# Second-level Winograd split of the P2 product in the MLP up-projection, with precomputed activation operands in DRAM

A Trainium2 kernel in Tile, reviewed for correctness before it was run.

## The reference

~~~python
import jax, jax.numpy as jnp
from jax import lax
import numpy as np
D_MODEL = 1024
BATCH = 1
SEQ = 1024
DEPTH = 1
HEAD_DIM = 64
A_Q_HEADS = 8
A_KV_HEADS = 2
A_GROUP = A_Q_HEADS // A_KV_HEADS
A_WINDOW = 128
B_HEADS = 8
B_BRANCHES = ((128, 1), (512, 4), (2048, 16))
ROT_DIM = HEAD_DIM // 4
ROPE_THETA = 500000.0
D_FF = 4 * D_MODEL
A_Q_W = A_Q_HEADS * HEAD_DIM
A_KV_W = A_KV_HEADS * HEAD_DIM
B_W = B_HEADS * HEAD_DIM
MIX_W = A_Q_W + B_W
IN_W = A_Q_W + 2 * A_KV_W + 3 * B_W
N_MOD = 6
BLOCK = 128
EPS = 1e-6
NEG_INF = -1e30
kernel_name = 'hybrid_swa_sink_dilated_sqrelu_block'
def rms_norm(x, g):
    xf = x.astype(jnp.float32)
    y = xf * lax.rsqrt(jnp.mean(xf * xf, axis=-1, keepdims=True) + EPS)
    return (y * g.astype(jnp.float32)).astype(x.dtype)
def partial_rope(x, cos, sin):
    half = ROT_DIM // 2
    x1 = x[..., :half].astype(jnp.float32)
    x2 = x[..., half:ROT_DIM].astype(jnp.float32)
    rot = jnp.concatenate([x1 * cos - x2 * sin, x2 * cos + x1 * sin], axis=-1).astype(x.dtype)
    return jnp.concatenate([rot, x[..., ROT_DIM:]], axis=-1)
def banded_attention(q, k, v, max_dist, sink=None, return_lse=False):
    n, seq_len, hk, g, dh = q.shape
    blk = min(BLOCK, seq_len)
    nb = -(-seq_len // blk)
    lp = nb * blk
    pad = lp - seq_len
    if pad:
        q = jnp.pad(q, ((0, 0), (0, pad), (0, 0), (0, 0), (0, 0)))
        k = jnp.pad(k, ((0, 0), (0, pad), (0, 0), (0, 0)))
        v = jnp.pad(v, ((0, 0), (0, pad), (0, 0), (0, 0)))
    qb = q.reshape(n, nb, blk, hk, g, dh)
    kb = k.reshape(n, nb, blk, hk, dh)
    vb = v.reshape(n, nb, blk, hk, dh)
    kcat = jnp.concatenate([jnp.pad(kb, ((0, 0), (1, 0), (0, 0), (0, 0), (0, 0)))[:, :nb], kb], axis=2)
    vcat = jnp.concatenate([jnp.pad(vb, ((0, 0), (1, 0), (0, 0), (0, 0), (0, 0)))[:, :nb], vb], axis=2)
    s = jnp.einsum('ncqhgd,nckhd->nhgcqk', qb, kcat,
                   preferred_element_type=jnp.float32) * (1.0 / float(np.sqrt(dh)))
    blocks = jnp.arange(nb)[:, None, None]
    qpos = blocks * blk + jnp.arange(blk)[None, :, None]
    kpos = (blocks - 1) * blk + jnp.arange(2 * blk)[None, None, :]
    dist = qpos - kpos
    valid = (dist >= 0) & (dist <= max_dist) & (kpos >= 0)
    s = jnp.where(valid, s, NEG_INF)
    m = jnp.max(s, axis=-1, keepdims=True)
    if sink is not None:
        sk = sink.astype(jnp.float32).reshape(hk, g)[None, :, :, None, None, None]
        m = jnp.maximum(m, sk)
        p = jnp.exp(s - m)
        denom = jnp.sum(p, axis=-1, keepdims=True) + jnp.exp(sk - m)
    else:
        p = jnp.exp(s - m)
        denom = jnp.sum(p, axis=-1, keepdims=True)
    o = jnp.einsum('nhgcqk,nckhd->ncqhgd', p / denom, vcat.astype(jnp.float32))
    o = o.reshape(n, lp, hk, g, dh)[:, :seq_len]
    if return_lse:
        lse = (m + jnp.log(denom))[..., 0]
        lse = lse.transpose(0, 3, 4, 1, 2).reshape(n, lp, hk, g)[:, :seq_len]
        return o, lse
    return o
def dilated_mixture_attention(q, k, v):
    b, s, h, dh = q.shape
    outs, lses = [], []
    for window, d in B_BRANCHES:
        sub = s // d
        def to_sub(t):
            return t.reshape(b, sub, d, h, dh).transpose(0, 2, 1, 3, 4).reshape(b * d, sub, h, dh)
        o, lse = banded_attention(to_sub(q)[:, :, :, None, :], to_sub(k), to_sub(v),
                                  window // d, return_lse=True)
        outs.append(o[:, :, :, 0].reshape(b, d, sub, h, dh).transpose(0, 2, 1, 3, 4).reshape(b, s, h, dh))
        lses.append(lse[..., 0].reshape(b, d, sub, h).transpose(0, 2, 1, 3).reshape(b, s, h))
    w = jax.nn.softmax(jnp.stack(lses, axis=0), axis=0)
    return jnp.sum(w[..., None] * jnp.stack(outs, axis=0), axis=0)
def setup_inputs(seed: int = 0) -> dict:
    key = jax.random.key(seed)
    ks = jax.random.split(key, 17)
    f32 = jnp.float32
    def gain(k, n):
        return 1.0 + 0.05 * jax.random.normal(k, (DEPTH, n), f32)
    x = jax.random.normal(ks[0], (BATCH, SEQ, D_MODEL), f32)
    c = jax.random.normal(ks[1], (BATCH, D_MODEL), f32)
    offsets = jax.random.randint(ks[2], (BATCH, 1), 0, 1024, dtype=jnp.int32)
    positions = offsets + jnp.arange(SEQ, dtype=jnp.int32)[None, :]
    w_ada = jax.random.normal(ks[3], (DEPTH, D_MODEL, N_MOD * D_MODEL), f32) * D_MODEL ** -0.5
    b_ada = 0.02 * jax.random.normal(ks[4], (DEPTH, N_MOD * D_MODEL), f32)
    g_attn_pre = gain(ks[5], D_MODEL)
    g_attn_post = gain(ks[6], D_MODEL)
    w_in = jax.random.normal(ks[7], (DEPTH, D_MODEL, IN_W), f32) * D_MODEL ** -0.5
    sink_a = jax.random.normal(ks[8], (DEPTH, A_Q_HEADS), f32)
    g_mix_a = gain(ks[9], A_Q_W)
    g_mix_b = gain(ks[10], B_W)
    w_out = jax.random.normal(ks[11], (DEPTH, MIX_W, D_MODEL), f32) * MIX_W ** -0.5
    g_mlp_pre = gain(ks[12], D_MODEL)
    g_mlp_post = gain(ks[13], D_MODEL)
    w_up = jax.random.normal(ks[14], (DEPTH, D_MODEL, D_FF), f32) * D_MODEL ** -0.5
    w_down = jax.random.normal(ks[15], (DEPTH, D_FF, D_MODEL), f32) * D_FF ** -0.5
    return {'x': x, 'c': c, 'positions': positions, 'w_ada': w_ada, 'b_ada': b_ada,
            'g_attn_pre': g_attn_pre, 'g_attn_post': g_attn_post, 'w_in': w_in,
            'sink_a': sink_a, 'g_mix_a': g_mix_a, 'g_mix_b': g_mix_b, 'w_out': w_out,
            'g_mlp_pre': g_mlp_pre, 'g_mlp_post': g_mlp_post, 'w_up': w_up, 'w_down': w_down}
def reference(x, c, positions, w_ada, b_ada, g_attn_pre, g_attn_post, w_in, sink_a,
              g_mix_a, g_mix_b, w_out, g_mlp_pre, g_mlp_post, w_up, w_down):
    b, s, _ = x.shape
    inv_freq = ROPE_THETA ** (-jnp.arange(0, ROT_DIM, 2, dtype=jnp.float32) / ROT_DIM)
    ang = positions.astype(jnp.float32)[..., None] * inv_freq
    cos = jnp.cos(ang)[:, :, None, :]
    sin = jnp.sin(ang)[:, :, None, :]
    cond = jax.nn.silu(c)
    o1 = A_Q_W
    o2 = o1 + A_KV_W
    o3 = o2 + A_KV_W
    o4 = o3 + B_W
    o5 = o4 + B_W
    for l in range(DEPTH):
        mod = (cond @ w_ada[l] + b_ada[l]).astype(x.dtype)
        sh_a, sc_a, gt_a, sh_m, sc_m, gt_m = [m[:, None, :] for m in jnp.split(mod, N_MOD, axis=-1)]
        h = rms_norm(x, g_attn_pre[l]) * (1 + sc_a) + sh_a
        proj = h @ w_in[l]
        qa = partial_rope(proj[..., :o1].reshape(b, s, A_Q_HEADS, HEAD_DIM), cos, sin)
        ka = partial_rope(proj[..., o1:o2].reshape(b, s, A_KV_HEADS, HEAD_DIM), cos, sin)
        va = proj[..., o2:o3].reshape(b, s, A_KV_HEADS, HEAD_DIM)
        qb = partial_rope(proj[..., o3:o4].reshape(b, s, B_HEADS, HEAD_DIM), cos, sin)
        kb = partial_rope(proj[..., o4:o5].reshape(b, s, B_HEADS, HEAD_DIM), cos, sin)
        vb = proj[..., o5:].reshape(b, s, B_HEADS, HEAD_DIM)
        oa = banded_attention(qa.reshape(b, s, A_KV_HEADS, A_GROUP, HEAD_DIM), ka, va,
                              A_WINDOW - 1, sink=sink_a[l])
        oa = oa.reshape(b, s, A_Q_W).astype(x.dtype)
        ob = dilated_mixture_attention(qb, kb, vb).reshape(b, s, B_W).astype(x.dtype)
        mixed = jnp.concatenate([rms_norm(oa, g_mix_a[l]), rms_norm(ob, g_mix_b[l])], axis=-1)
        y = mixed @ w_out[l]
        x = x + gt_a * rms_norm(y, g_attn_post[l])
        h = rms_norm(x, g_mlp_pre[l]) * (1 + sc_m) + sh_m
        y = jnp.square(jax.nn.relu(h @ w_up[l])) @ w_down[l]
        x = x + gt_m * rms_norm(y, g_mlp_post[l])
    return x
_drawn_inputs = setup_inputs
def setup_inputs(seed=0):
    import zlib
    import numpy as np
    out = dict(_drawn_inputs(seed))
    spreads = {}
    factors = {'sink_a': 8.0, 'g_mix_a': 2.867, 'g_mix_b': 3.076}
    for name, (base, spread) in spreads.items():
        noise = np.random.default_rng([zlib.crc32(name.encode()), seed]).standard_normal(out[name].shape)
        drawn = base * np.exp(spread * noise) if base else spread * noise
        out[name] = __import__('jax').numpy.asarray(drawn.astype(out[name].dtype))
    for name, factor in factors.items():
        out[name] = (out[name] * factor).astype(out[name].dtype)
    return out
~~~

## The kernel before

This version passed the check below.

Parts that the change does not touch are left out, as marked.

~~~python
from contextlib import ExitStack
from functools import partial
import numpy as np
import concourse.bass as bass
import concourse.tile as tile
from concourse import mybir
from concourse._compat import with_exitstack
F32 = mybir.dt.float32
F32R = mybir.dt.float32r
I32 = mybir.dt.int32
BF16 = mybir.dt.bfloat16
AF = mybir.ActivationFunctionType
ALU = mybir.AluOpType
PSUM = bass.MemoryType.PSUM
DRAM = bass.MemoryType.DRAM
P = 128
D = 1024
S = 1024
KC = D // P
TB = S // P
FF = 4096
EPS = 1e-6
BIG = 1e30
INV_FREQ = [1.0, 0.1939227432012558, 0.03760603070259094, 0.007292664609849453,
# ... lines 25 to 34 left out
TWO_PI = 2.0 * np.pi
COARSE = _split_const(np.longdouble(TWO_PI) * 4096 + np.longdouble(2.4492935982947064e-16) * 4096, 15, 7, 8)
FINE = _split_const(np.longdouble(TWO_PI) + np.longdouble(2.4492935982947064e-16), 3, 12, 4)
ROUND = float(3 << 22)
_INS = ["x", "positions", "w_mod", "w_ada", "w_in", "w_out", "w_up", "w_down"]
CW_ID = 0
CW_C = CW_ID + P
CW_SINK = CW_C + KC
CW_COL = CW_SINK + 8
CW_F = CW_COL + 56
CW_SCL = CW_F + 8
HEAD = CW_SCL + 2
CW_MB = HEAD
CW_MN = CW_MB + 512
CW_MF = CW_MN + 256
CW_MA = CW_MF + P
CW_SW = CW_MA + 256
CW_PK = CW_SW + 256
CW_GT = CW_PK + 8
CW = CW_GT + 32
PARTS_B = (((0, 64, 2, "q", 0, 2), (1, 64, 2, "k", 0, 2)), ((0, 64, 2, "q", 1, 2), (1, 64, 2, "k", 1, 2)), ())
PARTS_A = (((0, 64, 2, "q", 0, 4), (1, 64, 2, "k", 0, 1)), ((0, 128, 1, "q", 1, 2),), ((0, 64, 1, "q", 2, 4),))
FIRST_B = [*range(0, 8), *range(16, 24), *range(8, 16), *range(24, 32)]
ROWS_B = [FIRST_B[r // 2] if r % 2 == 0 else 32 + r // 2 for r in range(64)]
ROWS_A = [r // 4 if r % 4 == 0 else 16 + 3 * (r // 4) + r % 4 - 1 for r in range(64)]
# ... lines 60 to 128 left out
SURE = dict(s=0.3, t=0.3, pv=0.3, post=0.3, fin=1.0, pm=1.2, misc=0.3, mod=0.3)
BONUS = dict(POOL=1.5)
PW = 0.0
# ... lines 132 to 136 left out
class Res:
    def __init__(self, n):
        self.free = [0.0] * n
    def give(self, t, n=1, eng="PE"):
        self.free += [t + lat(eng, "DVE")] * n
class Step:
# ... lines 143 to 285 left out
def t_sb(n):
    return 0.16 + 0.00083 * n
def t_as(n):
    return 0.2 + 0.00083 * n
def t_dv(n):
# ... lines 291 to 297 left out
AP_COST = 0.093
AP_DV = 0.066
@with_exitstack
def hybrid_block(ctx: ExitStack, tc: tile.TileContext, x, positions, w_mod, w_ada, w_in, w_out, w_up, w_down, consts, out):
    nc = tc.nc
    ctx.enter_context(tc.manual_schedule())
    V, A, G, T = nc.vector, nc.scalar, nc.gpsimd, nc.tensor
# ... lines 305 to 308 left out
    def pool(name, bufs=1, side="left", space=None, stack=ctx):
        kw = dict(name=name, bufs=bufs, reuse_waits="tile")
        if space is not None:
            kw["space"] = space
        else:
            kw["side"] = side
        return stack.enter_context(tc.tile_pool(**kw))
    const = ctx.enter_context(tc.tile_pool(name="const", bufs=1))
    small = ctx.enter_context(tc.tile_pool(name="small", bufs=6))
    dram = ctx.enter_context(tc.tile_pool(name="dram", bufs=1, space=DRAM))
    def ring_l(name, dtype=F32R):
        return ph2.left.tile([P, 1024], dtype, name=name, tag="left")
    def ring_r(name):
        return ph2.right.tile([P, 1024], F32, name=name, tag="right")
    def by_k(t):
        return t[:].rearrange("p (k n) -> p k n", k=KC)
    WR, WS, NP, NV, NF, NK, NQ, NT, NO = 6, 2, 4, 3, 2, 2, 2, 2, 2
    r_pj, r_x, r_t, r_s, r_o, r_d = Res(2), Res(1), Res(2), Res(2), Res(1), Res(0)
    r_stg, r_w, r_wst, r_hl = Res(5), Res(WR), Res(WS), Res(0)
    r_u, r_raw, r_h2, r_wo, r_s1, r_pre = Res(0), Res(0), Res(0), Res(0), Res(0), Res(2)
    r_vt = Res(1)
    r_vf, r_qf = Res(0), Res(1)
    r_v, r_k, r_q, r_p, r_ph, r_ot, r_tmp = Res(NV), Res(0), Res(0), Res(NP), Res(NT), Res(NO), Res(1)
    head = const.tile([P, HEAD], F32, name="head")
# ... lines 333 to 338 left out
    ones = const.tile([P, P], F32, name="ones")
    nhalf = const.tile([P, KC], F32, name="nhalf")
    cond = const.tile([P, KC], F32, name="cond")
    bb = const.tile([P, KC, 2], F32, name="bb")
    b1m = const.tile([P, KC], F32, name="b1m")
    g_a = const.tile([P, KC], F32, name="g_a")
    s_a = const.tile([P, KC], F32, name="s_a")
    g_m = const.tile([P, KC], F32, name="g_m")
    s_m = const.tile([P, KC], F32, name="s_m")
    cosw = const.tile([P, TB, 8], F32, name="cosw")
    sinw = const.tile([P, TB, 2, 8], F32, name="sinw")
    nsink = const.tile([P, 8], F32, name="nsink")
    ssq = const.tile([P, TB], F32, name="ssq")
    rstd = const.tile([P, TB], F32, name="rstd")
    gate_d = [dram.tile([1, D], F32, name=f"gate_d{i}") for i in range(2)]
    dots = const.tile([P, 4, KC], F32, name="dots")
    cond_d = dram.tile([1, D], F32, name="cond_d")
    s_dram = [[dram.tile([P, 1024], F32, name=f"s_dram{i}_{j}") for j in range(4)] for i in range(7)]
    t4_dram = [dram.tile([P, 1024], F32, name=f"t4_dram{j}") for j in range(4)]
    o_dram = [dram.tile([KC, P, 256], F32, name=f"o_dram{i}") for i in range(4)]
    v_dram = [dram.tile([512, 256], F32, name=f"v_dram{i}") for i in range(4)]
    x2_dram = [dram.tile([P, D], F32, name=f"x2_dram{i}") for i in range(TB)]
    left1, right0, rightv, right1 = ExitStack(), ExitStack(), ExitStack(), ExitStack()
    pool("pad_l", 1).tile([P, 24], F32, name="pad_l")
    pool("pad_r", 1, "right").tile([P, 24], F32, name="pad_r")
    hw = pool("hw", 1).tile([P, KC, 2, 1024], F32R, name="hw")
    stgp = pool("stg", 5)
    wpool = pool("wpool", WR, stack=left1)
    vring = pool("vring", NV, "right", stack=rightv)
    prp = pool("prp", 1, stack=left1)
    tabs = [prp.tile([P, S], F32, name=f"tab{i}") for i in range(2)]
# ... lines 370 to 379 left out
    st.a = st.d = 0.0
    st.e_s = Ev()
    def stage(name):
        return stgp.tile([P, 1024], F32, name=name, tag="stg")
    def load(emit, nbytes, deps=(), takes=(), prio=5, gives=(), after=None, n=1, late=0.0):
        return op("SP", nbytes / (345e3 if prio > -500 else 370e3), emit, deps, takes=takes, prio=prio, gives=gives, after=after, n=n, late=late)
    POOL_D1, POOL_D2 = (0.25, 0.65), (0.5, 1.2)
    def rsqrt_mean(dst, src, deps, dur):
        box, n = [], dst.shape[-1]
        def first():
            box.append(small.tile([P, 8], F32, name="rs_t", tag="rs_t", bufs=3))
            G.tensor_scalar(box[0][:, 0:n], src, EPS, None, ALU.add)
        e = op("POOL", dur[0], first, deps, prio=0)
        return op("POOL", dur[1], lambda: G.tensor_tensor(dst, box[0][:, 0:n], nhalf[:, 0:n], ALU.pow), [e], prio=0)
    FIRST = 8
    AHEAD = 6
    posi = p0.tile([P, TB], I32, name="posi")
    posf = p0.tile([P, TB], F32, name="posf")
    NWA, NH = 6, 3
# ... lines 399 to 401 left out
    for k in range(1, KC):
        order0 += [(k, 1), (k, 0)] + {1: [("w", 1)], 2: [("w", 2)], 3: [("w", 3)], 4: [("w", 4)], 5: [("w", 5)]}.get(k, [])
    beside = {a for n, a in enumerate(a for a in order0 if a[0] not in ("w", "x")) if n % 3 == 0}
    def r_in(a):
        return r_stg if a in beside else r_wa
    r_wa = Res(NWA)
    n_load = [0]
# ... lines 409 to 412 left out
    def in_turn(emit, nbytes, ring):
        before, mine = gone[0], Ev()
        gone[0] = mine
        def issued():
            mine.t = 0.0
        return load(emit, nbytes, [before], takes=[(ring, 1)] if ring else [], prio=pri(), after=issued)
    e_c = load(lambda: nc.sync.dma_start(head[:], consts[:, 0:HEAD]), 106496, prio=pri())
    wa_t, wa_e = {}, {}
    def place0(name):
        return p0.tile([P, 1024], F32, name=name, tag="wa", bufs=NWA)
# ... lines 423 to 428 left out
    def load_x(tb):
        def emit():
            x_t[tb] = p0.tile([P, 1024], F32, name="x_sb", tag="x_sb", bufs=TB)
# ... lines 432 to 434 left out
    def load_w(u, i, prio=None, deps=()):
        def emit():
            t = w_raw[u, i] = prp.tile([P, 512], F32, name="w_st", tag="w_st", bufs=WS)
# ... lines 438 to 442 left out
    def split_w(*a):
        def hi():
            w = w_hl[a] = wpool.tile([P, 2, 512], F32R, name="w_hl", tag="w_hl")
# ... lines 446 to 465 left out
    ones_r = p0.tile([P, 512], F32R, name="ones_r")
# ... lines 467 to 474 left out
    e_sin = op("ACT", 1.5, lambda: A.activation(small.tile([P, 8], F32, name="rs_t", tag="rs_t", bufs=3)[:, 0:1], ones[:, 0:1],
# ... lines 476 to 483 left out
    condb, bc = prp.tile([P, D], F32, name="condb"), {}
    e = e_cond = op("DVE", 0.52 + t_dv(D), f_cond, [e], takes=[(r_wa, 1)], prio=0)
    e_condb = []
    for n in range(2):
        def f_bc(n=n):
            bc[n] = pt.tile([P, 512], F32, name="pbc", tag="t")
# ... lines 490 to 501 left out
    ang = p0.tile([P, TB, 8], F32, name="ang")
    kq = p0.tile([P, TB, 8], F32, name="kq")
# ... lines 504 to 525 left out
    def x_block(tb):
        def f_sq():
            junk = p0.tile([P, D], BF16, name="junk", tag="junk", bufs=2)
            A.activation(junk[:], x_t[tb][:], AF.Square, scale=1.0 / 32, accum_out=ssq[:, tb:tb + 1])
        def f_sq2():
            junk = p0.tile([P, D], BF16, name="junk", tag="junk", bufs=2)
# ... lines 532 to 563 left out
    def mod_chunk(k, half):
# ... lines 565 to 568 left out
        def tr():
            b["ps"] = bank.tile([P, 4, P], F32, name="pxt", tag=tag)
# ... lines 571 to 576 left out
        def full():
            b["h"] = p0.tile([P, 4, P], F32, name="h", tag="h", bufs=NH)
# ... lines 579 to 594 left out
    e_rope = op("DVE", 0.15, lambda: V.tensor_scalar(sinw[:, :, 0], sinw[:, :, 1], -1.0, None, ALU.mult),
                [e, e_hl[2, 1]], prio=0)
    def tables(groups, place, r_place, r_bank, bank, deps):
        for i in range(2):
            b = {}
# ... lines 600 to 620 left out
    tables([(0, 2, 4), (1, 8, 1)], lambda: place0("rows"), r_wa, r_t,
           lambda: pt.tile([P, 4, P], F32, name="ptab", tag="t"), [[], []])
    qs, ks, vs, e_q, e_k, n_in = {}, {}, {}, {}, {}, {}
    acc_at = [(pj, "pj", r_pj)] * 2 + [(po, "o", r_o)] + [(psp, "s", r_s)] * 2 + [(pt, "t", r_t)]
    def evac(u, x, c, get_ps, done, r_bank):
# ... lines 626 to 638 left out
        if c == 0:
# ... lines 640 to 651 left out
            eh = op("ACT", t_ps(512) if u else t_sb(512), lambda: A.copy(b["t"][:, 0], f_sum()), [e0], prio=2)
            def f_lo(eng):
                return lambda: eng.tensor_tensor(b["t"][:, 1], f_sum(), b["f"][:, 0], ALU.subtract)
            if u:
# ... lines 656 to 658 left out
        elif parts:
            n = P if c < 2 else parts[-1][1]
            sc_ = scl[0] if isb else None
            def f_hi():
                f_new()
                A.mul(b["t"][:n, 0], get_ps()[:n], -0.125 if sc_ is None else sc_[:n])
            def f_lo():
                V.scalar_tensor_tensor(b["t"][:n, 1], get_ps()[:n], -0.125 if sc_ is None else sc_[:n],
                                       b["f"][:n, 0], ALU.mult, ALU.subtract)
            eh = op("ACT", t_ps(512) + AP_COST, f_hi, [done, e_rot[u, x]], takes=[(r_stg, 1)], prio=2)
            el = op("DVE", t_dv(512) + AP_DV, f_lo, [eh], gives=[(r_bank, 1)] if c < 2 else [], prio=2)
        if parts:
            for whose in ("k", "q") if c == 0 else ("q", "k"):
# ... lines 672 to 676 left out
                for s_ in ((0, 1) if not both else (None,)):
                    new = c == 0 and whose == "k" and s_ in (0, None)
                    def f_st(s_=s_, new=new, mine=mine, whose=whose, nh=nh, both=both):
                        if new:
                            if not x:
                                ks[u] = kring.tile([P, 2, 1024], F32R, name="kt", tag="kt")
                            qs[u, x] = qring.tile([P, 4, 512], F32R, name="qt", tag="qt")
# ... lines 684 to 707 left out
        def f_vt():
            b["vt"] = prp.tile([P, 512], F32, name="vt", tag="vt", bufs=1)
            A.copy(b["vt"][:64 * nh], get_ps()[o:])
        e = op("ACT", t_ps(512), f_vt, [done] + ([el] if parts else []), takes=[(r_vt, 1)], gives=[(r_bank, 1)], prio=2)
        def f_pv():
            b["pv"] = px.tile([P, 4, 64 * nh], F32, name="pv", tag="x")
            for j in range(4):
                T.transpose(b["pv"][:, j], b["vt"][:64 * nh, j * P:(j + 1) * P], ident[:64 * nh, :64 * nh])
        e = pe_op("post", 0.43, f_pv, [e], takes=[(r_x, 1), (r_v, 1)], gives=[(r_vt, 1)])
        def part(s_):
            return vs[u, x][:, :, :nh, s_], b["pv"][:].rearrange("p j (h d) -> p j h d", h=nh)
        def f_vh():
            vs[u, x] = vring.tile([P, 4, 2, 2, 64], F32R, name="v_hl", tag="v")
# ... lines 721 to 731 left out
        def f_vf():
            vf[u] = vfring.tile([P, 4, 2, 2, 64], F32R, name="v_far", tag="vf")
# ... lines 734 to 737 left out
    vf, e_vf = {}, {}
    def dense(dur, emit, deps, **kw):
        return pe_op("dense", dur, emit, deps, **kw)
    def w_at(u, c, k):
        return divmod(3 * k + c, 4) if u == 0 else (2 * c + k // 4, k % 4)
    def proj_mm(ps, u, c, k, x, part):
        i, n = w_at(u, c, k)
        t, w = slice(k * P, (k + 1) * P), w_hl[u, i]
# ... lines 746 to 765 left out
    def first_unit():
# ... lines 767 to 770 left out
        accs[FILL] = acc_at[FILL][0].tile([P, 512], F32, name="acc", tag=acc_at[FILL][1])
        acc_at[FILL][2].free.pop()
        for i, (k, part, x, c) in enumerate(order):
# ... lines 774 to 776 left out
            def emit(k=k, part=part, x=x, c=c, a=a, pl=pl, tag=tag, first=first):
                if first:
                    accs[a] = pl.tile([P, 512], F32, name="acc", tag=tag)
                fill.open |= a == FILL
                proj_mm(accs[a], 0, c, k, x, part)
            def after(k=k, part=part):
                if part:
                    tick()
# ... lines 785 to 793 left out
    def proj_tile(u, x, c):
        b = []
        for k in range(KC):
            def emit(k=k):
                if k == 0:
                    b.append(pj.tile([P, 512], F32, name="pj", tag="pj"))
# ... lines 800 to 814 left out
    def feed_proj():
        if len(sc.pe.get("dense", [])) <= 4 and todo_dense:
# ... lines 817 to 819 left out
            if (u, x, c) == (1, 1, 1):
                e_tab[:] = [], []
                tables([(0, 1, 4)], lambda: stage("rows"), r_stg, r_x,
                       lambda: px.tile([P, 4, P], F32, name="ptab", tag="x"), [[e_rot[1, 0]], [e_rot[1, 1]]])
            proj_tile(u, x, c)
        return not todo_dense
    def open_attention():
# ... lines 827 to 841 left out
        masks = mkp.tile([P, CW - CW_MB], F32, name="masks")
# ... lines 843 to 853 left out
    NADA = 3 * KC
# ... lines 855 to 938 left out
    T_FAR = (0.46, 0.57, 0.46, 0.88)
    UB = 2 * (2 * (0.108 + 0.117 + 0.173 + 0.227) + 0.113 * 10 + 0.43 * 3 + 2.25 + 0.113 * 15 + sum(T_FAR))
    UA = 0.86 * 8 + 0.43 * 15 + 0.43 * 15
# ... lines 942 to 956 left out
    def s_b(i, it, rec):
# ... lines 958 to 960 left out
        for qi in range(2):
            qb = 2 * tp + qi
            W = (qb + 1) * P
            b = {}
            def f_s(qi=qi, qb=qb, W=W, b=b):
                if qi == 0:
                    rec.tile = pprob.tile([P, 4 * 257], F32, name="p_sb", tag="p")
                off = 2 * tp * P + P if qi else 0
                rec.p.append(rec.tile[:, off:off + W])
                b["mn"] = small.tile([P, 2], F32, name="mn", tag="mn")
                s = b["s"] = psp.tile([P, 512], F32, name="s_ps", tag="s")
# ... lines 972 to 985 left out
            def f_exp(qi=qi, b=b):
                b["den"] = small.tile([P, 1], F32, name="den", tag="den")
# ... lines 988 to 994 left out
    def s_far(i, it, rec):
# ... lines 996 to 999 left out
        def part(eng):
            def f():
                b["q"] = vfring.tile([P, 2, 4, P], F32R, name="q_far", tag="qf", bufs=1)
# ... lines 1003 to 1006 left out
        PARTS = (((0, 0, 0, 256), (0, 1, 256, 256)), ((0, 2, 512, 384),), ((0, 3, 0, 512),),
                 tuple((1, r, 512 + r * P, P) for r in range(4)))
        for g, parts in enumerate(PARTS):
            dur = sum(2 * t_mm(n) for _, _, _, n in parts)
            def f_s(g=g, parts=parts):
                if g == 0:
                    b["st"] = small.tile([P, 2, 2, 4, 2], F32, name="st_far", tag="st_far", bufs=3)
                if g % 2 == 0:
                    rec.tile = pprob.tile([P, 4 * 257], F32, name="p_sb", tag="p")
                s = psp.tile([P, 512], F32, name="s_ps", tag="s")
# ... lines 1017 to 1046 left out
        def f_z():
            z, t = small.tile([P, 2, 4, 8], F32, name="z_far", tag="z_far", bufs=1), b["st"]
# ... lines 1049 to 1053 left out
        def f_x():
            b["x"] = pt.tile([P, 2, 32], F32, name="x_far", tag="t")
# ... lines 1056 to 1058 left out
        def f_sel():
            x = b["x"][:].rearrange("p w (g h c) -> p w g h c", g=4, h=4)
            y = small.tile([P, 2, 4, 4, 2], F32, name="y_far", tag="y_far", bufs=1)
# ... lines 1062 to 1066 left out
        def f_ref():
            b["d"] = small.tile([P, 2, 2, 4], F32, name="d_far", tag="d_far", bufs=2)
            b["a"] = small.tile([P, 2, 4], F32, name="a_far", tag="a_far", bufs=3)
# ... lines 1070 to 1084 left out
        for w in range(2):
            for j in range(4):
                n = P if w else (256, 256, 384, 512)[j]
                def part(eng, w=w, j=j):
                    return lambda: eng.tensor_scalar(rec.pw[w][j], rec.pw[w][j], b["a"][:, w, j:j + 1], 1.0,
                                                     ALU.mult, ALU.mult)
                rec.e_p[w].append(op(("POOL", "DVE"), (t_pts(n) + 0.05, t_d2(n) + AP_DV + 0.2), (part(G), part(V)), [e], prio=1))
    def s_a_(i, it, rec):
# ... lines 1093 to 1099 left out
        def f_sink():
            rec.p = pprob.tile([P, 4 * 257], F32, name="p_sb", tag="p")[:].rearrange("p (h k) -> p h k", h=4)
            G.tensor_copy(rec.p[:, :, 256], nsink[:, 4 * kv:4 * kv + 4])
            b["mn"] = small.tile([P, 4], F32, name="mn4", tag="mn4", bufs=4)
            b["den"] = small.tile([P, 4], F32, name="den4", tag="den4", bufs=4)
        es = op("POOL", 0.15, f_sink, [e_cols], takes=[(r_p, 1)], prio=2)
        for j in range(2):
            def f_s(j=j):
                s = b["s", j] = psp.tile([P, 2, 256], F32, name="s_ps", tag="s")
# ... lines 1109 to 1131 left out
        e = op("DVE", 0.17, lambda: V.reciprocal(b["den"][:], b["den"][:]), ea, prio=0)
        def part(h, eng):
            def f():
                p, d = rec.p[:, h, k0:256], b["den"][:, h:h + 1]
# ... lines 1136 to 1143 left out
    def t_pv(i, it, rec, ch, nch):
# ... lines 1145 to 1149 left out
        def f_t():
            p = b["pt"] = pt.tile([P, 512], F32, name="pt_ps", tag="t")
# ... lines 1152 to 1165 left out
        def f_hi():
            b["ph"] = pth.tile([P, 2, 512], F32R, name="ph", tag="ph")
            A.copy(b["ph"][:, 0, :w], b["pt"][:, :w])
        eh = op("ACT", t_ps(w), f_hi, [et], prio=0)
        def f_lo():
            V.tensor_tensor(b["ph"][:, 1, :w], b["pt"][:, :w], b["ph"][:, 0, :w].bitcast(F32), ALU.subtract)
        el = op("DVE", t_dv(w), f_lo, [eh], gives=[(r_t, 1)], prio=0)
        def f_pv():
            if ch == 0:
                rec.o = (px if i % 2 else po).tile([P, 512], F32, name="o_ps", tag="x" if i % 2 else "o")
# ... lines 1176 to 1208 left out
        if isb:
            u, tp, h = it
            def f_o1():
                ob["tmp"] = opool.tile([64, 512], F32, name="otmp", tag="otmp", bufs=1)
                A.copy(ob["tmp"][:, :256], rec.o[64:128, :256])
            def f_o2():
                ob["ot"] = opool.tile([64, 512], F32, name="ot", tag="ot")[:, :256]
# ... lines 1216 to 1220 left out
        else:
            u, qb = it
            kv = u
            def f_o1():
                ob["tmp"] = opool.tile([64, 512], F32, name="otmp", tag="otmp", bufs=1)
                A.copy(ob["tmp"][:], rec.o[64:128])
            e0 = op("ACT", t_ps(512), f_o1, [ep], takes=[(r_tmp, 1)], prio=0)
            def f_o2():
                ob["ot"] = opool.tile([64, 512], F32, name="ot", tag="ot")
# ... lines 1230 to 1237 left out
    def t_far(i, it, rec, ch, nch):
# ... lines 1239 to 1245 left out
        N = len(blocks)
        def f_t():
            p = b["pt"] = pt.tile([P, 512], F32, name="pt_ps", tag="t")
# ... lines 1249 to 1258 left out
        def f_hi():
            b["ph"] = pth.tile([P, 2, 512], F32R, name="ph", tag="ph")
            A.copy(*views(0))
        def f_lo():
            V.tensor_tensor(views(1)[0], views(1)[1], views(0)[0].bitcast(F32), ALU.subtract)
        eh = op("ACT", t_ps(N * P), f_hi, [et], prio=0)
        el = op("DVE", t_dv(N * P), f_lo, [eh], gives=[(r_t, 1)], prio=0)
        def f_pv():
            if ch == 0:
                rec.o = (px if i % 2 else po).tile([P, 512], F32, name="o_ps", tag="x" if i % 2 else "o")
# ... lines 1269 to 1296 left out
        def f_o1():
            ob["tmp"] = opool.tile([64, 512], F32, name="otmp", tag="otmp", bufs=1)
            A.copy(ob["tmp"][:], rec.o[64:128])
        e0 = op("ACT", t_ps(512), f_o1, [ep], takes=[(r_tmp, 1)], prio=0)
        def f_o2():
            ob["ot"] = opool.tile([64, 512], F32, name="ot", tag="ot")
# ... lines 1303 to 1322 left out
    def load_wo():
# ... lines 1324 to 1327 left out
        for k in range(KC):
# ... lines 1329 to 1333 left out
            def f_h(k=k, g=g):
                A.mul(hw[:, k, 0], ph2.raw[k][:], g)
            def f_lo(k=k, g=g):
                V.scalar_tensor_tensor(hw[:, k, 1], ph2.raw[k][:], g, hw[:, k, 0].bitcast(F32), ALU.mult,
                                       ALU.subtract)
# ... lines 1339 to 1359 left out
    def open_left():
# ... lines 1361 to 1364 left out
        ph2.junk = pool("junk2", 1).tile([P, D], BF16, name="junk2")
# ... lines 1366 to 1398 left out
    pairs = []
    def free_pair(i):
        pairs.append(i)
        r_hl.give(sc.end)
    def new_pair():
        i = pairs.pop(0)
        return i, (hw[:, i, 0], hw[:, i, 1])
    def last_chain(b, ey, ex):
        hs = (slice(0, 512), slice(512, 1024))
        kw = dict(prio=-1, crit=3)
        def sq(i, col, dep):
            def f():
                if not col and not i:
                    b["st"] = small.tile([P, 8], F32, name="st_l", tag="st_l", bufs=1)
                A.activation(ph2.junk[:, hs[i]], b["y"][:, hs[i]], AF.Square, accum_out=b["st"][:, col + i:col + i + 1])
            return op("ACT", t_as(512) + 0.19, f, dep, **kw)
        def norm(col, e0, e1):
            def c(i):
                return b["st"][:, col + i:col + i + 1]
# ... lines 1418 to 1451 left out
    def out_block(tb):
# ... lines 1453 to 1457 left out
        if tb == 4:
            def f_set():
                A.activation(small.tile([P, 8], F32, name="rs_t", tag="rs_t", bufs=3)[:, 0:1], ones[:, 0:1], AF.Sqrt)
# ... lines 1461 to 1463 left out
        def front(g):
            m0, n = g[0], len(g)
            ks = slice(4 * m0, 4 * m0 + 4 * n)
            def f_lo():
                if not m0:
                    b["ot"] = by_k(stage("o_sb") if tb == 0 else ring_l("o_sb", F32))
# ... lines 1470 to 1500 left out
            def f_pm():
                b["pm", m0] = (pt if early else px).tile([P, 2], F32, name="pm_o", tag="t" if early else "x")
                for i in range(n):
                    T.matmul(b["pm", m0][:, i:i + 1], b["sq", m0][:, i, 0], ones[:, 0:1], start=True, stop=True)
                if not m0:
                    b["rab"] = small.tile([P, 2], F32, name="rab", tag="rab", bufs=2)
# ... lines 1507 to 1509 left out
            def f_r1():
                t = small.tile([P, 8], F32, name="rs_t", tag="rs_t", bufs=3)
# ... lines 1512 to 1529 left out
        for n, m, k in order:
# ... lines 1531 to 1535 left out
            def f_mm(k=k, n=n, m=m, c0=c0, bank=bank, tag=tag):
                if k == 4 * m:
                    b["ps", n, m] = bank.tile([P, 512], F32, name="y_ps", tag=tag)
# ... lines 1539 to 1567 left out
        def f_sq(col, first):
            def f():
                if first:
                    b["st"] = small.tile([P, 4], F32, name="st2", tag="st2", bufs=3)
                A.activation(ph2.junk[:], b["y"][:], AF.Square, accum_out=b["st"][:, col:col + 1])
            return f
        def norm(col, dep):
            bx = []
            def f1():
                t = small.tile([P, 8], F32, name="rs_t", tag="rs_t", bufs=3)
# ... lines 1578 to 1602 left out
        for kg in range(2):
            def f_t(kg=kg):
                b["px", kg] = pt.tile([P, 4, P], F32, name="px2", tag="t")
# ... lines 1606 to 1640 left out
    NW = 4
    ORDER = ("P1", "P2", "P6", "P5", "P7", "P3", "P4")
    LAST = ("P1", "P2", "P6", "P5", "P3", "P7", "P4")
    CHAIN = ("P1", "P6", "P7", "P4")
    OPERANDS = dict(P1=("11", "11"), P2=("12", "21"), P6=("S2", "T2"), P5=("S1", "T1"), P7=("S3", "T3"),
                    P3=("S4", "22"), P4=("22", "T4"))
    GOES_TO = dict(P1="11", P2="11", P6="12", P5="22", P7="22", P3="12", P4="21")
    BANKS = ([(pj, "pj", r_pj)] * 2 + [(psp, "s", r_s)] * 2,
# ... lines 1649 to 1655 left out
    class Join:
        def __init__(self, ring, n, users):
            self.ring, self.n, self.users = ring, n, users
        def hit(self):
            self.users -= 1
            if not self.users:
                if self.ring:
                    self.ring.give(sc.end, self.n)
                else:
                    for i in self.n:
                        free_pair(i)
    def half(h):
        if h not in halves:
            t = halves[h] = Tok()
            t.b, t.e_b, t.a, t.e_a, t.c, t.e_c, t.banks, t.e_bank = {}, {}, {}, {}, {}, {}, {}, {}
            t.free = {}
        return halves[h]
    def two(t):
        return t[:].rearrange("p (k n) -> p k n", k=2)
    def halves_of(x):
        return x.rearrange("p (k n) -> p k n", k=2)
    def load_raw(h, q):
# ... lines 1678 to 1692 left out
    def flat(x):
        return x[:] if len(x.shape) == 2 else x.rearrange("p k n -> p (k n)")
    def split(prio, rec, side, src, deps, free, pieces=None):
        out = rec.hl[side] = [None, None]
        evs = [None, None]
# ... lines 1698 to 1726 left out
    def by_j(evs):
        return (lambda j: [evs[j]]) if len(evs) == 2 else (lambda j: list(evs))
    def events(h):
        t = half(h)
        def ea(q):
            e = t.e_a[q]
            if len(e) == 4 and h:
# ... lines 1734 to 1737 left out
        return ea, eb
    def sums(h, p):
        t = half(h)
        fr = t.free
# ... lines 1742 to 1810 left out
    PIECES = (slice(0, 3 * P), slice(3 * P, 4 * P))
    def pair(x):
        return x if len(x.shape) == 3 else two(x)
    def first_sums(t):
# ... lines 1815 to 1819 left out
        for i, c in enumerate(PIECES):
            for j in range(2):
                def f_s1(i=i, j=j, c=c):
                    if not i:
                        t.a["S1"][j] = ring_r("sum_S1")
# ... lines 1825 to 1850 left out
    def sc_give(r):
        r.give(sc.end)
    def add_up(prio, tiles, evs, ev, ring, new, out, x, y, alu, free, before, place, crit=0):
        tiles[out] = [None, None] if new else tiles[place]
        deps_x, deps_y = ev(x), ev(y)
# ... lines 1856 to 1877 left out
    def load_parts(rec, p):
# ... lines 1879 to 1881 left out
        for j in range(2):
            def emit(j=j):
                i_, rec.hl["A"][j] = new_pair()
                rec.join[j].n.append(i_)
                for x, y in zip(rec.hl["A"][j], s_dram[i][2 * j:2 * j + 2]):
                    nc.sync.dma_start(x.bitcast(F32), y[:])
            evs.append([load(emit, 1048576, e_sd[i][2 * j:2 * j + 2], takes=[(r_hl, 1)], prio=40)])
        return evs
    def load_t4(rec, deps):
        rec.hl["B"] = [[None, None], [None, None]]
        evs = []
        for j in range(2):
            def emit(j=j):
                i_, rec.hl["B"][j] = new_pair()
                rec.join[j].n.append(i_)
                for x, y in zip(rec.hl["B"][j], t4_dram[2 * j:2 * j + 2]):
                    nc.sync.dma_start(x.bitcast(F32), y[:])
            evs.append([load(emit, 1048576, e_t4[2 * j:2 * j + 2] + deps, takes=[(r_hl, 1)], prio=40)])
        return evs
    e_t4 = []
    def make_t4(j):
        b, ev = {}, {}
        w = NW - 1
        for q in ("11", "12", "22", "21"):
            r, c = int(q[0]) - 1, int(q[1]) - 1
            r0 = 2048 * r + 512 * w + 256 * j
            def emit(q=q, r0=r0, c=c):
                b[q] = stage(f"t4_{q}")
                nc.sync.dma_start(two(b[q]), w_down[r0:r0 + 256, 512 * c:512 * c + 512].rearrange("(k p) n -> p k n", p=P))
            ev[q] = load(emit, 524288, [], takes=[(r_stg, 1)], prio=60)
        e = ev["11"]
        for x, y in (("12", "11"), ("22", "12"), ("21", "22")):
            e = op("DVE", t_dv(D), lambda x=x, y=y: V.tensor_tensor(b[x][:], b[x][:], b[y][:], ALU.subtract),
                   [e, ev[x]], gives=[(r_stg, 1)], prio=300)
        def f_hi():
            b["hi"] = stage("t4_hi")
            A.copy(b["hi"][:].bitcast(F32R), b["21"][:])
        eh = op("ACT", t_as(D), f_hi, [e], takes=[(r_stg, 1)], prio=300)
        e_t4.append(load(lambda: nc.sync.dma_start(t4_dram[2 * j][:], b["hi"][:]), 524288, [eh], prio=61))
        def f_lo():
            b["lo"] = stage("t4_lo")
            V.tensor_tensor(b["lo"][:].bitcast(F32R), b["21"][:], b["hi"][:], ALU.subtract)
        el = op("DVE", t_dv(D), f_lo, [eh], takes=[(r_stg, 1)], gives=[(r_stg, 1)], prio=300)
        e_t4.append(load(lambda: nc.sync.dma_start(t4_dram[2 * j + 1][:], b["lo"][:]), 524288, [el],
                         gives=[(r_stg, 2)], prio=61))
    def feed_t4():
        n = len(e_t4) // 2
        if ml.begun >= 26 + 6 * n:
            make_t4(n)
        return len(e_t4) == 4
    def product(h, p):
        t = half(h)
        up_ = h % 2 == 0
        q = ml.seq.index((h, p))
        rec = Tok()
        rec.hl = {}
        if p == "P1":
            t.sp = {}
        rec.join = [Join(None, [], 3 if h == 0 else 1) for _ in range(2)]
        if not q:
            sums(h, p)
        prep(h, p, rec)
        ch = 0 if p in CHAIN else 1
        banks = BANKS[ch if up_ else 1 - ch]
        starts, ends = p in ("P1", "P2", "P5"), p in ("P2", "P3", "P4")
        if starts:
            t.banks[ch], t.e_bank[ch] = [None] * 4, [None] * 4
        stat, mov = ("B", "A") if up_ else ("A", "B")
        ps = t.banks[ch]
        order = [(m, k) for k in range(4) for m in range(4)]
        if (h, p) in (ml.seq[-1], (0, "P2")):
            order.sort()
        for m, k in order:
            bank, tag, r_b = banks[m]
            def f_mm(m=m, k=k, bank=bank, tag=tag):
                if starts and k == 0:
                    ps[m] = bank.tile([P, 512], F32, name="mlp_ps", tag=tag)
                j, kk = divmod(k, 2)
                sh, sl = (halves_of(x)[:, kk, m * P:(m + 1) * P] for x in rec.hl[stat][j])
                mh, ml_ = (halves_of(x)[:, kk] for x in rec.hl[mov][j])
                kw = dict(skip_group_check=True)
                T.matmul(ps[m][:], sh, mh, start=starts and k == 0, stop=False, **kw)
                T.matmul(ps[m][:], sh, ml_, start=False, stop=False, **kw)
                T.matmul(ps[m][:], sl, mh, start=False, stop=k == 3, **kw)
            def after(m=m, k=k):
                if (m, k) == order[0]:
                    ml.begun = q + 1
                if m == 3 and k % 2:
                    rec.join[k // 2].hit()
            deps = rec.e_hl[k // 2] + ([t.e_bank[ch][m]] if k == 0 and not starts else [])
            e = dense(0.69, f_mm, deps, takes=[(r_b, 1)] if starts and k == 0 else [], after=after)
            if k == 3:
                t.e_bank[ch][m] = (read_up if up_ else read_down)(h, p, m, e, ps, [(r_b, 1)] if ends else [])
        if q + 1 < len(ml.seq):
            sums(*ml.seq[q + 1])
    def read_up(h, p, m, e, ps, gives):
        t, q = half(h), GOES_TO[p]
        j = m // 2
        first = p in ("P1", "P6", "P5", "P4")
        if first and m == 0:
            t.c[q], t.e_c[q] = [None, None], [None] * 4
        def z():
            if t.c[q][j] is None:
# ... lines 1985 to 2020 left out
    def finish(tb, n, e):
# ... lines 2022 to 2024 left out
        def f_sq():
            if first:
                s.t = small.tile([P, 4], F32, name="st3", tag="st3", bufs=TB)
            A.activation(ph2.junk[:, :512], ml.y[tb][:, cs], AF.Square, accum_out=s.t[:, n:n + 1])
        late = 0 if tb >= TB // 2 and not first else 100
        esq = op("ACT", t_as(512) + 0.19, f_sq, [e] + ([] if first else [s.e0]), prio=1 + late)
        if first:
            s.e0 = esq
# ... lines 2033 to 2036 left out
            def f_lx():
                s.x = stage("x2_sb") if tb < TB // 2 else ring_r("x2_sb")
                nc.sync.dma_start(s.x[:], x2_dram[tb][:])
            r = r_stg if tb < TB // 2 else r_raw
            s.ex = load(f_lx, 524288, [e_x2[tb]], takes=[(r, 1)], prio=900 + tb)
            return
# ... lines 2043 to 2050 left out
        e = op("POOL", 0.9, lambda: G.tensor_tensor(s.t[:, 3:4], s.t[:, 2:3], nhalf[:, :1], ALU.pow), [e], prio=0)
        for i, hf in enumerate((s.n0, 1 - s.n0)):
            e1 = op("DVE", t_dv(512) + AP_DV, lambda hf=hf: V.scalar_tensor_tensor(
                s.x[:, 512 * hf:512 * hf + 512], s.yg[hf](), s.t[:, 3:4], s.x[:, 512 * hf:512 * hf + 512],
                ALU.mult, ALU.add), [e, s.ex] + s.eg, prio=late)
            def sent(i=i):
                ml.done += i
            load(lambda hf=hf: nc.sync.dma_start(out[tb * P:(tb + 1) * P, 512 * hf:512 * hf + 512],
                                                 s.x[:, 512 * hf:512 * hf + 512]), 262144, [e1],
                 gives=[(r_u, 1)] if i else [], prio=-1, after=sent)
    RAW = ("11", "12", "22", "21")
    def open_raw():
        if not hasattr(ph2, "right") or len(e_x2) < 4:
            return False
        for q in RAW:
            load_raw(0, q)
        t = half(0)
        t.free.update({"11": joins(r_raw, 2), "T1": joins(r_s1, 2), "B22": joins(r_raw, 3)})
        sum_ = partial(add_up, 9, crit=-1)
        eb = events(0)[1]
        sum_(t.b, t.e_b, eb, r_s1, ring_r, "T1", "12", "11", ALU.subtract, [t.free["11"]], None, None)
        sum_(t.b, t.e_b, eb, r_raw, ring_r, "T2", "22", "T1", ALU.subtract, [t.free["B22"], t.free["T1"]], None, None)
        return True
    def feed_mlp():
        if st.out_done < TB or 0 not in halves:
            return False
        while ml.fed < len(ml.seq) and ml.fed <= ml.begun + 1:
            h, p = ml.seq[ml.fed]
            product(h, p)
            if h + 1 < 2 * NW and p in ("P5", "P7"):
                for q in ("11", "21") if p == "P5" else ("12", "22"):
                    load_raw(h + 1, q)
            ml.fed += 1
        return ml.fed == len(ml.seq)
    def feed_ada2():
        if ml.begun <= 24:
            return False
        def f_gate():
            ml.gate = ring_r("gate_m")
            nc.sync.dma_start(ml.gate[:], gate_d[1][0:1].to_broadcast([P, D]))
        ml.e_gate = load(f_gate, 524288, [e_mod[3]], takes=[(r_h2, 1)], prio=17)
        return True
    def feed_gate():
        if ml.begun <= 8:
            return False
        last_gate()
        return True
    sc.launch += [open_raw, feed_mlp, feed_gate, feed_ada2, feed_t4]
    LEAD = 0.8
    def prefer():
        if st.d < 5.99 and st.d - st.a < LEAD:
            return ("post", "misc", "pm", "mod", "fin", "xt", "tab", "dense", "pv", "s", "t")
        return ("post", "misc", "pm", "mod", "fin", "xt", "tab", "pv", "s", "t", "dense")
    sc.run(prefer)
    left = [o.kind or o.emit for q in list(sc.queue.values()) + list(sc.pe.values()) for o in q]
    assert not left and ml.fed == len(ml.seq) and ml.done == TB, (len(left), left[:5], ml.fed, ml.done, st.__dict__)
def kernel(**inputs):
    import concourse.bacc as _bacc
    import concourse.tile as _tile
    from concourse import mybir as _mybir
    from concourse.bass_utils import run_bass_kernel_spmd as _run
    nc = _bacc.Bacc("TRN2", target_bir_lowering=False, num_devices=1, dynamic_dma_scratch_size=1024)
    arrays, args = {}, []
    for name, a in _host({n: np.asarray(a) for n, a in inputs.items()}).items():
        arrays[f"in_{name}"] = a
        args.append(nc.dram_tensor(f"in_{name}", a.shape, _mybir.dt.from_np(a.dtype), kind="ExternalInput").ap())
    o = nc.dram_tensor("out_x", (1, S, D), F32, kind="ExternalOutput").ap()
# ... lines 2118 to 2122 left out
~~~

## The change

The MLP already multiplies 1024-wide blocks with a seven-product Winograd scheme. This change applies the scheme once more inside product P2 of up-halves 2, 4 and 6, so seven 256-wide mini products replace eight. The activation operands (a11, a12, a22, s1 to s4) are built once by `make_l2`, split into hi and lo parts, and kept in `l2_dram`. The weight sums t1 to t4 are formed on the fly in staging tiles, and partial sums that share terms stay in PSUM across minis to save vector additions.

~~~diff
--- before.py
+++ after.py
@@ -353,8 +353,9 @@
     gate_d = [dram.tile([1, D], F32, name=f"gate_d{i}") for i in range(2)]
     dots = const.tile([P, 4, KC], F32, name="dots")
     cond_d = dram.tile([1, D], F32, name="cond_d")
     s_dram = [[dram.tile([P, 1024], F32, name=f"s_dram{i}_{j}") for j in range(4)] for i in range(7)]
+    l2_dram = {p: [dram.tile([P, 1024], F32, name=f"l2_{p}_{j}") for j in range(7)] for p in ("P2",)}
     t4_dram = [dram.tile([P, 1024], F32, name=f"t4_dram{j}") for j in range(4)]
     o_dram = [dram.tile([KC, P, 256], F32, name=f"o_dram{i}") for i in range(4)]
     v_dram = [dram.tile([512, 256], F32, name=f"v_dram{i}") for i in range(4)]
     x2_dram = [dram.tile([P, D], F32, name=f"x2_dram{i}") for i in range(TB)]
@@ -1928,8 +1929,157 @@
         n = len(e_t4) // 2
         if ml.begun >= 26 + 6 * n:
             make_t4(n)
         return len(e_t4) == 4
+    DEEP = {(h, "P2") for h in (2,4,6,)}
+    MINIS = (("a11", "b11", 0, ((0, 0),)), ("s1", "t1", 1, ((1, 1),)), ("a12", "b21", 2, ((0, 0),)),
+             ("s2", "t2", 0, ((0, 1),)), ("s4", "b22", 1, ((0, 1),)), ("a22", "t4", 3, ((1, 0),)),
+             ("s3", "t3", 0, ((1, 1), (1, 0))))
+    PLACE = {m[0]: n for n, m in enumerate(MINIS)}
+    e_l2 = {}
+    def quarter(x, n):
+        return two(x)[:, :, 256 * n:256 * n + 256]
+    def part(x, n):
+        return halves_of(x[:, 512 * n:512 * n + 512])
+    def make_l2(p):
+        i, b, ev, er = ORDER.index(p), {}, {}, []
+        to = l2_dram[p]
+        e_l2[p] = {m[0]: [] for m in MINIS}
+        for a, j, n in (("a11", 0, 0), ("a12", 1, 0), ("a22", 1, 1)):
+            for x in range(2):
+                def emit(a=a, j=j, n=n, x=x):
+                    nc.sync.dma_start(part(to[PLACE[a]], x), quarter(s_dram[i][2 * j + x], n))
+                e_l2[p][a].append(load(emit, 524288, [e_sd[i][2 * j + x]], prio=62))
+        for j in range(2):
+            for x in range(2):
+                def emit(j=j, x=x):
+                    b[j, x] = stage(f"l2_{j}{x}")
+                    nc.sync.dma_start(b[j, x][:], s_dram[i][2 * j + x][:])
+                ev[j, x] = load(emit, 524288, [e_sd[i][2 * j + x]], takes=[(r_stg, 1)], prio=60)
+            def f_raw(j=j):
+                V.tensor_tensor(b[j, 0][:], b[j, 0][:], b[j, 1][:], ALU.add)
+            er.append(op("DVE", t_dv(D), f_raw, [ev[j, 0], ev[j, 1]], gives=[(r_stg, 1)], prio=300))
+        def a_(n, j):
+            return quarter(b[j, 0], n)
+        def f_s1():
+            b["s"] = stage("l2_s")
+            V.tensor_tensor(part(b["s"], 0), a_(1, 0), a_(1, 1), ALU.add)
+        es = {"s1": op("DVE", t_dv(512), f_s1, er, takes=[(r_stg, 1)], prio=300)}
+        es["s2"] = op("DVE", t_dv(512), lambda: V.tensor_tensor(part(b["s"], 1), part(b["s"], 0), a_(0, 0), ALU.subtract),
+                      [es["s1"]], prio=300)
+        es["s3"] = op("DVE", t_dv(512), lambda: V.tensor_tensor(a_(1, 0), a_(0, 0), a_(1, 0), ALU.subtract),
+                      [es["s1"]], prio=300)
+        es["s4"] = op("DVE", t_dv(512), lambda: V.tensor_tensor(a_(0, 1), a_(0, 1), part(b["s"], 1), ALU.subtract),
+                      [es["s2"]], prio=300)
+        where = dict(s1=lambda: part(b["s"], 0), s2=lambda: part(b["s"], 1), s3=lambda: a_(1, 0), s4=lambda: a_(0, 1))
+        both = Join(r_stg, 1, 3)
+        ends = dict(s1=both.hit, s2=both.hit, s3=lambda: r_stg.give(sc.end), s4=lambda: (both.hit(), r_stg.give(sc.end)))
+        for a in ("s1", "s2", "s3", "s4"):
+            def f_hi(a=a):
+                b[a] = stage("l2_o")
+                A.copy(part(b[a], 0).bitcast(F32R), where[a]())
+            def f_lo(a=a):
+                V.tensor_tensor(part(b[a], 1).bitcast(F32R), where[a](), part(b[a], 0), ALU.subtract)
+            eh = op("ACT", t_as(512), f_hi, [es[a]], takes=[(r_stg, 1)], prio=300)
+            el = op("DVE", t_dv(512), f_lo, [eh, es["s4"]], prio=300, after=ends[a])
+            e_l2[p][a].append(load(lambda a=a: nc.sync.dma_start(to[PLACE[a]][:], b[a][:]), 524288, [eh, el],
+                                   gives=[(r_stg, 1)], prio=61))
+    def feed_l2():
+        if ml.begun < 9:
+            return False
+        make_l2("P2")
+        return True
+    def product_fine(h, p):
+        t, q = half(h), ml.seq.index((h, p))
+        pr = 10.5 + q
+        to = GOES_TO[p]
+        name = OPERANDS[p][1]
+        banks = BANKS[0 if p in CHAIN else 1]
+        ps, slot, issued = [None] * 4, {}, {}
+        raw = t.b[name]
+        ev = events(h)[1](name)
+        tmp = {}
+        at = dict(t1=("x", 0), t2=("x", 1), t4=("y", 0), t3=("y", 1))
+        src = dict(b11=lambda: quarter(raw[0], 0), b12=lambda: quarter(raw[0], 1), b21=lambda: quarter(raw[1], 0),
+                   b22=lambda: quarter(raw[1], 1))
+        for k, (x, n) in at.items():
+            src[k] = lambda x=x, n=n: part(tmp[x], n)
+        e_b = {k: ev(int(k[1]) - 1) for k in ("b11", "b12", "b21", "b22")}
+        join = dict(x=Join(r_stg, 1, 3), y=Join(r_stg, 1, 2))
+        used = [[], []]
+        for k, u, v in (("t1", "b12", "b11"), ("t2", "b22", "t1"), ("t4", "b21", "t2"), ("t3", "b22", "b12")):
+            x, n = at[k]
+            def f(k=k, u=u, v=v, x=x, n=n):
+                if not n:
+                    tmp[x] = stage(f"fine_{x}")
+                V.tensor_tensor(src[k](), src[u](), src[v](), ALU.subtract)
+            e_b[k] = [op("DVE", t_dv(512), f, e_b[u] + e_b[v] + (e_b["t4"] if k == "t3" else []),
+                         takes=[] if n else [(r_stg, 1)], prio=pr - 0.5, after=join["x"].hit if k == "t4" else None)]
+            for c in (u, v):
+                if c[0] == "b":
+                    used[int(c[1]) - 1] += e_b[k]
+        zs = {}
+        for n in range(2):
+            for f_ in range(2):
+                zs[n, f_] = t.e_c[to][2 * f_:2 * f_ + 2]
+        e_z = {}
+        def z(n, f_):
+            return quarter(t.c[to][f_], n)
+        last_of = {m[2]: k for k, m in enumerate(MINIS)}
+        last_z = {c: k for k, m in enumerate(MINIS) for c in m[3]}
+        e_read = {}
+        for k, (a, b, bank_n, cells) in enumerate(MINIS):
+            bank, tag, r_b = banks[bank_n]
+            issued[k] = Ev()
+            def f_a(k=k, a=a):
+                slot[k] = new_pair()[0]
+                nc.sync.dma_start(hw[:, slot[k], 0].bitcast(F32), l2_dram[p][PLACE[a]][:])
+            def out_(k=k):
+                issued[k].t = max(0.0, sc.clk["SP"] - 0.6)
+            ea = load(f_a, 524288, e_l2[p][a], takes=[(r_hl, 1)], prio=40, after=out_)
+            def f_hi(k=k, b=b):
+                A.copy(halves_of(hw[:, slot[k], 1, 0:512]), src[b]())
+            def f_lo(k=k, b=b):
+                V.tensor_tensor(halves_of(hw[:, slot[k], 1, 512:1024]), src[b](), halves_of(hw[:, slot[k], 1, 0:512]).bitcast(F32),
+                                ALU.subtract)
+            e1 = op("ACT", t_as(512), f_hi, e_b[b] + [issued[k]], prio=pr)
+            e2 = op("DVE", t_dv(512), f_lo, e_b[b] + [e1], prio=pr, after=join[at[b][0]].hit if b in at else None)
+            if b[0] == "b":
+                used[int(b[1]) - 1] += [e1, e2]
+            start = bank_n not in e_read
+            def f_mm(k=k, bank=bank, tag=tag, bank_n=bank_n, start=start):
+                if start:
+                    ps[bank_n] = bank.tile([P, 512], F32, name="mlp_ps", tag=tag)
+                i = slot[k]
+                kw = dict(skip_group_check=True)
+                for m in range(2):
+                    d = ps[bank_n][:, 256 * m:256 * m + 256]
+                    for kk in range(2):
+                        c = 256 * kk
+                        mh, ml_ = hw[:, i, 0, c:c + 256], hw[:, i, 0, 512 + c:768 + c]
+                        sh, sl = (hw[:, i, 1, g + c + P * m:g + c + P * m + P] for g in (0, 512))
+                        T.matmul(d, sh, mh, start=start and kk == 0, stop=False, **kw)
+                        T.matmul(d, sh, ml_, start=False, stop=False, **kw)
+                        T.matmul(d, sl, mh, start=False, stop=kk == 1, **kw)
+            def after(k=k):
+                if k == 0:
+                    ml.begun = q + 1
+                free_pair(slot[k])
+            em = dense(1.37, f_mm, [ea, e1, e2] + e_read.get(bank_n, []), takes=[(r_b, 1)] if start else [], after=after)
+            e_read[bank_n] = []
+            for c in cells:
+                def f_z(c=c, bank_n=bank_n):
+                    V.tensor_tensor(z(*c), z(*c), halves_of(ps[bank_n][:]), ALU.add)
+                zs[c] = [op("DVE", t_dv(512), f_z, [em] + zs[c], prio=1,
+                            gives=[(r_b, 1)] if last_of[bank_n] == k and c == cells[-1] else [])]
+                e_read[bank_n] += zs[c]
+                if last_z[c] == k:
+                    er = op("ACT", t_as(512), lambda c=c: A.activation(z(*c), z(*c), AF.Relu), zs[c], prio=1)
+                    e_z[c] = op("ACT", t_as(512), lambda c=c: A.activation(z(*c), z(*c), AF.Square), [er], prio=1)
+        t.e_c[to] = [e_z[n, f_] for f_ in range(2) for n in range(2)]
+        t.sp["B", name] = used
+        if q + 1 < len(ml.seq):
+            sums(*ml.seq[q + 1])
     def product(h, p):
         t = half(h)
         up_ = h % 2 == 0
         q = ml.seq.index((h, p))
@@ -2075,9 +2225,9 @@
         if st.out_done < TB or 0 not in halves:
             return False
         while ml.fed < len(ml.seq) and ml.fed <= ml.begun + 1:
             h, p = ml.seq[ml.fed]
-            product(h, p)
+            (product_fine if (h, p) in DEEP else product)(h, p)
             if h + 1 < 2 * NW and p in ("P5", "P7"):
                 for q in ("11", "21") if p == "P5" else ("12", "22"):
                     load_raw(h + 1, q)
             ml.fed += 1
@@ -2094,9 +2244,9 @@
         if ml.begun <= 8:
             return False
         last_gate()
         return True
-    sc.launch += [open_raw, feed_mlp, feed_gate, feed_ada2, feed_t4]
+    sc.launch += [open_raw, feed_mlp, feed_gate, feed_ada2, feed_t4, feed_l2]
     LEAD = 0.8
     def prefer():
         if st.d < 5.99 and st.d - st.a < LEAD:
             return ("post", "misc", "pm", "mod", "fin", "xt", "tab", "dense", "pv", "s", "t")
~~~

## The check

The check is the build for the chip, then a run in the instruction-level simulator with its race detector on. The run must end, and the outputs must be finite and agree with the reference within bounds. The ways it can end:

A. it passes
B. a data race: two accesses to the same memory (SBUF, PSUM or DRAM) that nothing orders, a PSUM bank conflict among them
C. a semaphore race: a wait that different increments can meet, or an increment or clear that is not ordered with a wait and can change what the wait sees
D. deadlock or hang: instructions wait on each other for ever, whether the build finds the cycle, the simulator stops, or the run times out
E. NaN or inf turns up in an output or on the way
F. wrong values: finite, but they differ from the reference by more than the check allows
G. a read of memory that was never written or still holds another tile's data, or an access out of bounds
H. the build refuses the kernel: no space, an operand or instruction that the hardware rules do not allow, or a check of the builder such as low-precision accumulation
I. the chip stops the program with an error

## The review, before the run

**PSUM accumulation (highest risk).** `MINIS` keeps running sums in banks. Bank 0 takes minis 0, 3 and 6 (P1, then P1+P6, then P1+P6+P7). Bank 1 takes minis 1 and 4 (P5, then P5+P3). Banks 2 and 3 take one mini each.

Each mini writes two column groups of one 2 KiB bank: `d = ps[bank_n][:, 256 * m:256 * m + 256]`, m = 0 and 1. The flag is `start=start and kk == 0`, with no test on m, so a starting mini raises it twice in the same bank.

The Trainium skill's PSUM page says a starting matmul clears the written-bits of the whole bank on the quadrants it touches, leaving the data. A later non-starting matmul overwrites wherever the bit is clear.

Tracing bank 0:
- Mini 0, m=0: start clears the bank. Columns 0-255 get P1 and their bits are set.
- Mini 0, m=1: start clears the bank again, including the bits of columns 0-255. Only 256-511 end with bits set. The data of 0-255 is still P1, so the first read into cell (0,0) is correct.
- Mini 3, `start` False: the first matmul on columns 0-255 finds clear bits and overwrites. P1 is lost there; columns 256-511 accumulate correctly.
- Mini 6: columns 0-255 hold P6+P7 without P1.

Bank 1 does the same: mini 4 overwrites P5 in columns 0-255.

So in the first 128-feature block, cell (0,1) lacks P1 and P5, and cells (1,0) and (1,1) lack P1. The missing P1 covers 256 of 1024 contraction terms, roughly 0.5 standard deviation of a pre-activation. This repeats in three of four FF chunks, for tokens 0-511, and then passes through relu, square and the down-projection. The result is finite but far beyond rounding. `skip_group_check=True` removes the builder's objection, if it has one.

The old `product` gave each m its own bank, so one start per bank was correct there.

**Algebra.** T4 is B21−T2, so every sign is plus. C11=P1+P2, C12=P1+P6+P5+P3, C21=P1+P6+P7+P4 and C22=P1+P6+P7+P5 match the `cells` lists. This is safe apart from the flags.

**Read before re-accumulate.** `e_read.get(bank_n, [])` makes minis 3, 4 and 6 wait for the vector reads. Banks are given back at `last_of` = {0:6, 1:4, 2:2, 3:5}, on the last cell. Safe.

**Layouts.** The `l2_dram` tile is hi [2,256] then lo [2,256]. The moving slices `c:c+256` and `512+c:768+c` match, and so do the stationary slices `g + c + P*m`. `z(n, f_)` is [P, 2, 256], the same shape as `halves_of(ps)`.

**`make_l2` in-place sums.** s1 reads A21 before s3 overwrites it. s4 overwrites A12 after s2. A12 itself goes from `s_dram` directly. Safe.

**Staging ring (5 slots).** `make_l2` holds four, falls to two after the raw sums, then adds `s` and the `l2_o` outputs. `both` has three hits (s1, s2, s4); s3 and s4 return one raw tile each. In `product_fine`, x has three hits (t1, t2, and the t4 sum) and y has two. Counts balance.

**hw pairs.** One is taken per mini load and freed in `after`. The copies wait on `issued[k]`, so the slot is known. Competition with the next product's pairs looks survivable because mini loads are queued first.

**Ordering in DRAM.** The copies wait on `e_sd`, and each mini load waits on `e_l2`. `make_l2` starts at `begun >= 9`; the first fine product is index 15 if halves run in sequence. All tiles are tracked.

**Raw weight reuse.** `t.sp["B", name] = used` lists readers per raw tile. The hidden consumer's expected form is a small residual risk.

**Numerics.** A second level with hi/lo splits loses little accuracy.

Least trusted place: `start=start and kk == 0` inside `for m in range(2)`.

A 0.09, B 0.03, C 0.01, D 0.04, E 0.01, F 0.75, G 0.02, H 0.04, I 0.01

Forecast: F.

## The result

The version gave wrong values.

~~~text
output 0 (1, 1024, 1024): relative error 1.205e-01 (under 2e-2 is asked for); farthest at (0, 161, 503): 5.118617057800293 for 2.1175155639648438
~~~

## The repair

A later version passed the same check. Against the failing version:

~~~diff
--- before.py
+++ after.py
@@ -2051,19 +2051,19 @@
                     ps[bank_n] = bank.tile([P, 512], F32, name="mlp_ps", tag=tag)
                 i = slot[k]
                 kw = dict(skip_group_check=True)
                 for m in range(2):
                     d = ps[bank_n][:, 256 * m:256 * m + 256]
                     for kk in range(2):
                         c = 256 * kk
                         mh, ml_ = hw[:, i, 0, c:c + 256], hw[:, i, 0, 512 + c:768 + c]
                         sh, sl = (hw[:, i, 1, g + c + P * m:g + c + P * m + P] for g in (0, 512))
-                        T.matmul(d, sh, mh, start=start and kk == 0, stop=False, **kw)
+                        T.matmul(d, sh, mh, start=start and not (kk or m), stop=False, **kw)
                         T.matmul(d, sh, ml_, start=False, stop=False, **kw)
                         T.matmul(d, sl, mh, start=False, stop=kk == 1, **kw)
             def after(k=k):
                 if k == 0:
                     ml.begun = q + 1
                 free_pair(slot[k])
             em = dense(1.37, f_mm, [ea, e1, e2] + e_read.get(bank_n, []), takes=[(r_b, 1)] if start else [], after=after)
             e_read[bank_n] = []
             for c in cells:
~~~

## Why

The fault is the start flag inside `for m in range(2)`: `T.matmul(d, sh, mh, start=start and kk == 0, stop=False, **kw)`. The destination `d = ps[bank_n][:, 256 * m:256 * m + 256]` puts both values of m in one [128, 512] fp32 tile, which is one bank. A mini that opens a bank therefore raises the start flag twice there, once for m=0 and once for m=1.

A starting matmul clears the written-bits of the whole bank on the quadrants it writes and leaves the data outside its own output. A later matmul without the flag adds where a bit is set and overwrites where it is clear (the Trainium skill's page on PSUM).

Bank 0 serves minis 0, 3 and 6:
- Mini 0, m=0 writes columns 0-255 and sets their bits. This is product P1 (a11·b11).
- Mini 0, m=1 starts again. The bits of columns 0-255 are cleared, while their data stays P1. Cell (0,0) is then read correctly.
- Mini 3 (s2·t2) has `start` False. Its first matmul on columns 0-255 finds clear bits and overwrites P1. Columns 256-511 add as intended.
- Mini 6 (s3·t3) adds to that, so columns 0-255 hold P6+P7 instead of P1+P6+P7.

Bank 1 serves minis 1 and 4. Mini 4 (s4·b22) overwrites P5 (s1·t1) in columns 0-255 in the same way. Banks 2 and 3 serve one mini each. All matmuls of m=0 there are finished before m=1 starts, so nothing is lost.

Columns 0-255 are the m=0 block, the first 128 features of each 256-feature half. There the cells come out as follows:
- (0,1) lacks P1 and P5.
- (1,0) and (1,1) lack P1.
- (0,0) is right.

`DEEP` applies this in halves 2, 4 and 6. The wrong pre-activations pass through Relu, Square and the down-projection. The sums that remain are made of finite products, so the result is finite but wrong, in line with the reported relative error of 1.205e-01 against 2e-2. If the moving columns are tokens in natural order, row 161 lies in token half 0, where cell (0,1) is the damaged one. The size of the error was not derived from the code.

The repair changes one expression to `start=start and not (kk or m)`. Only the first matmul issued in the bank now starts. It clears all 512 columns, so m=1's first matmul finds clear bits and overwrites, with no flag needed. No later clear wipes columns 0-255, so minis 3, 4 and 6 add in both halves. The column groups are disjoint and cover the same 128 partitions, which is the idiom that page allows. This cures the arithmetic and does not merely quiet the check.

Nothing else differs in the later version, which passed. So the signs and cell lists of `MINIS`, `make_l2`, the slices into `hw`, the staging ring, the pair hand-over and `t.sp["B", name] = used` did not cause this failure. `skip_group_check=True` is present in the passing version and in the old `product`. What the check would say without it is not run. `stop=kk == 1` is unchanged too.

The evidence does not give a map of the wrong elements, only the relative error and the worst one.

## On a chip

Yes, it would do harm on a chip. The Trainium skill's PSUM page reports that on trn2 a second starting matmul in a bank and quadrant clears the first group's bits, so its next matmul overwrites its partial sum and no error is raised. This kernel was not run on a chip in anything shown.

## The review in hindsight

The review named the fault and the letter. The deciding step was to see that the flag has "no test on m", and then to follow the written-bits of bank 0 through minis 0, 3 and 6 instead of stopping at mini 0, whose own result is correct. The comparison with the old `product`, where `banks[m]` gave each m its own bank, explains why the same-looking flag was right before.

Two points are weaker. The line that "`skip_group_check=True` removes the builder's objection" names an objection that nothing shown states.

The size estimate counts only P1. Cell (0,1) also loses P5, a product of sums (s1·t1), so the estimate is too low there. That did not affect the forecast.

## What to carry to other kernels

When several column groups share one PSUM bank, trace the written-bits over every later matmul into that bank: a start flag on the second group clears the first group's bits in the quadrants it writes but leaves its data. If the first group's matmuls had all been issued before that, the first read still looks right, and the loss appears when a later product is meant to add. On trn2, raise the flag once, on the first matmul issued in the bank, check that it writes every quadrant the other groups use and that none of them can be issued before it, and let the other disjoint columns overwrite through their clear bits. Look for this when a loop that used one bank per index is changed to pack several indices into one bank and keep running sums there.
